# A change to a kernel

A Trainium2 kernel in raw Bass. Each change is traced through the code before it is run; then its result is given, and at the end why.

## The inputs

From the reference program:

~~~python
D_MODEL = 1024
BATCH = 1
SEQ = 128
DEPTH = 2
DEC_BATCH = 1
DEC_SEQ = 1024
PAST_LEN = 128
GRID_W = 64
EPS = 1e-6
D_A = 512
SHORT_K = 3
EMB_DIM = 33
FILT_ORDER = 64
DECAY_TARGET = 1e-2
FAST_DECAY_PCT = 0.3
SLOW_DECAY_PCT = 1.5
MIN_DECAY = math.log(DECAY_TARGET) / SLOW_DECAY_PCT
MAX_DECAY = math.log(DECAY_TARGET) / FAST_DECAY_PCT
N_HEADS_B = 8
Q_RANK = 256
KV_RANK = 256
NOPE_DIM = 64
ROPE_DIM = 32
V_DIM = 64
ROPE_BASE = 10000.0
D_B = N_HEADS_B * V_DIM
QK_DIM = NOPE_DIM + ROPE_DIM
ATTN_SCALE = 1.0 / math.sqrt(QK_DIM)
Q_BLOCK = 128
D_C = 1024
N_GROUPS_C = 8
G_C = D_C // N_GROUPS_C
N_EVEN = (DEPTH + 1) // 2
N_ODD = DEPTH // 2
IN_E = 4 * D_A + Q_RANK + KV_RANK + ROPE_DIM + D_B
SPLIT_E = [3 * D_A, 4 * D_A, 4 * D_A + Q_RANK, 4 * D_A + Q_RANK + KV_RANK, 4 * D_A + Q_RANK + KV_RANK + ROPE_DIM]
kernel_name = 'hybrid_hyena_mla_fnet_prefix_step'
~~~

The reference program's inputs, by name, type and shape:

~~~text
x_prompt: float32 [1, 128, 1024]
x_sample: float32 [1, 1024, 1024]
c: float32 [1, 1024]
cache_ckv: float32 [1, 1, 128, 256]
cache_krope: float32 [1, 1, 128, 32]
c_ctx: float32 [1024]
norm_g: float32 [2, 1024]
w_mod: float32 [2, 1024, 3072]
b_mod: float32 [2, 3072]
w_in_e: float32 [1, 1024, 3104]
conv_w: float32 [1, 3, 1536]
conv_b: float32 [1, 1536]
filt_w1: float32 [1, 33, 64]
filt_b1: float32 [1, 64]
filt_w2: float32 [1, 64, 64]
filt_b2: float32 [1, 64]
filt_w3: float32 [1, 64, 1024]
hyena_skip: float32 [1, 512]
q_norm_g: float32 [1, 256]
kv_norm_g: float32 [1, 256]
w_uq: float32 [1, 256, 768]
w_ukv: float32 [1, 256, 1024]
w_out_e: float32 [1, 1024, 1024]
w_in_o: float32 [1, 1024, 2048]
fnet_w: float32 [1, 8, 128, 128]
w_out_o: float32 [1, 1024, 1024]
final_g: float32 [1024]
~~~

## The kernel

This version passes the check below. Parts that the changes do not touch are left out, as marked.

~~~python
import math
from contextlib import ExitStack
import numpy as np
import concourse.bass as bass
from concourse import mybir
F32 = mybir.dt.float32
F32R = mybir.dt.float32r
ALU = mybir.AluOpType
ACT = mybir.ActivationFunctionType
P = 128
D = 1024
KT = D // P
LS, LP = 1024, 128
TOK = LS + LP
NT = TOK // P
PROMPT = NT - 1
# ... lines 17 to 20 left out
CA = DA // P
# ... lines 22 to 24 left out
HEADS, NOPE, ROPE, VD, RANK = 8, 64, 32, 64, 256
# ... lines 26 to 34 left out
GROUPS = 8
FQ = HALF // 2 + 2
LAT = 2 * RANK + ROPE
R_BMOD, R_NG, R_CW, R_CB, R_SKIP, R_ALL = 0, 48, 64, 100, 112, 116
# ... lines 39 to 42 left out
def build(nc, T):
    ctx = ExitStack()
    with ctx:
# ... lines 46 to 55 left out
        def split(ap, a):
            return ap.rearrange("p (a b) -> p a b", a=a)
        H, H_r = sb("H", 18432, True)
        H2 = 9216
        SCR, SCR_r = sb("SCR", 9600, True)
        WR, WR_r = sb("WR", 5120, True)
        KV, KV_r = sb("KV", 12544, True)
        WX, WX_r = sb("WX", 1024, True)
        KR_, VR = KV[:, 0:7424], KV[:, 7424:12544]
        bank = ctx.enter_context(nc.psum_tensor("bank", [P, 8, 512], F32))
        def banks(b, n, lo, hi):
            return bank[:, b:b + n, :].rearrange("p a n -> p (a n)")[:, lo:hi]
        ident = sb("ident", P)
        ones = sb("ones", P)
# ... lines 70 to 73 left out
        modc = split(sb("modc", 96)[:, :], 48)
        gsc = split(sb("gsc", 32)[:, :], 16)
# ... lines 76 to 89 left out
        ssq = sb("ssq", 3 * NT)
        rstd = sb("rstd", 3 * NT)
# ... lines 92 to 95 left out
        nmax = sb("nmax", 2)
        rsum = sb("rsum", 2)
        rinv = sb("rinv", 2)
# ... lines 99 to 105 stand in the diff
        zz = H[:, H2:H2 + NK * 4 * DA].rearrange("p (k q n) -> p k q n", k=NK, q=4)
# ... lines 107 to 118 stand in the diff
        ga = SCR[:, 3 * TOK:4 * TOK]
        gb = SCR[:, 4 * TOK:5 * TOK]
        f_z = KR_[:, 4864:4864 + TOK]
        f_x = KR_[:, 6144:6144 + TOK]
        f_r = KR_[:, 0:TOK]
        f_h = [split(SCR[:, 1024 * i:1024 * (i + 1)], 2) for i in range(2)]
# ... lines 125 to 131 left out
        ti = [split(m, 4) for m in (WR[:, 0:2048], WR[:, 2048:4096], SCR[:, 0:2048], SCR[:, 2048:4096])]
        qT = [SCR[:, TOK * i:TOK * (i + 1)] for i in range(2)]
        px = [SCR[:, TOK * (2 + i):TOK * (3 + i)] for i in range(2)]
        pT = [split(SCR[:, TOK * (4 + i):TOK * (5 + i)], NT) for i in range(2)]
        sgate = SCR[:, TOK * 6:TOK * 7]
        vpair = split(SCR[:, TOK * 7:TOK * 7 + 10 * P], 10)
# ... lines 138 to 146 stand in the diff
        xg_in = [SCR[:, 4096 + TOK * (2 + i):4096 + TOK * (3 + i)] for i in range(2)]
        w_v = split(WR[:, 0:1024], 2)
        w_q = [split(WR[:, 1024 + 256 * i:1280 + 256 * i], 2) for i in range(2)]
        w_k = [split(WR[:, 1536 + 128 * i:1664 + 128 * i], 2) for i in range(2)]
        rtmp = WR[:, 1792:2176]
# ... lines 152 to 159 stand in the diff
        vall = split(VR[:, :], 10)
        uT = VR[:, 0:TOK]
        sg = VR[:, TOK:2 * TOK]
# ... lines 163 to 170 stand in the diff
        tl = KR_[:, 0:16 * FQ].rearrange("p (n q k) -> p n q k", n=NK, q=4)
        cd = split(KR_[:, 4128:4644], 2)
        tt = split(KR_[:, 4644:5676], 4)
        yt = KR_[:, 5676:6828]
        cg = KR_[:, 6828:7084]
        tlp = split(KR_[:, 7084:7340], 2)
# ... lines 177 to 181 left out
        x_in = sems("x_in", NT)
        x_sq, x_rs, x_n = sem("x_sq"), sem("x_rs"), sem("x_n")
        x_T, h_full, h_hi, h_lo = sem("x_T"), sem("h_full"), sem("h_hi"), sem("h_lo")
# ... lines 185 to 200 left out
        wv_in, wq_in, v_all_mm, v_all_cp = sem("wv_in"), sems("wq_in", 2), sem("v_all_mm"), sem("v_all_cp")
        dg_made, dg_mm, gb_cp = sem("dg_made"), sem("dg_mm"), sem("gb_cp")
        pj_mm, pj_q, pj_k = sem("pj_mm"), sem("pj_q"), sem("pj_k")
        v_pair, pads_made = sem("v_pair"), sem("pads_made")
# ... lines 205 to 207 left out
        wo_in, wo_his, wo_los = sems("wo_in", 2), sem("wo_his"), sem("wo_los")
        y_his, y_los = sem("y_his"), sem("y_los")
        uw_his, uw_los, gw_his, gw_los = sem("uw_his"), sem("uw_los"), sem("gw_his"), sem("gw_los")
        g_mm, g_add = sem("g_mm"), sem("g_add")
        tl_in = sem("tl_in")
        ow_in, fw_in = sems("ow_in", 2), sem("fw_in")
        csw_mm, csw_cp, u_mm, u_cp, gt_mm, gt_cp = (sem(n) for n in ("csw_mm", "csw_cp", "u_mm", "u_cp", "gt_mm", "gt_cp"))
        ab_mm, ab_e, ab_o = sem("ab_mm"), sem("ab_e"), sem("ab_o")
        y_mm, cd_cp, y_rel, y_done = sem("y_mm"), sem("cd_cp"), sem("y_rel"), sem("y_done")
# ... lines 217 to 238 left out
        def _(sp):
# ... lines 240 to 245 left out
            for t in range(NT):
                src = T["x_prompt"] if t == PROMPT else T["x_sample"][t * P:(t + 1) * P, :]
# ... lines 248 to 250 left out
            with sp.Fori(1, 3) as i:
                for s in range(4):
                    src = T["w_mod"][bass.ds(i * 4 + s, 1)].rearrange("a p k n -> p a k n")
# ... lines 254 to 270 left out
            def w_load(j, ahead, used, c):
                src = T["w_in"][j, ahead:CA][bass.ds(c, 1)].rearrange("a p k n -> p a k n")
# ... lines 273 to 280 left out
            for a, b in ((0, 6), (6, 7), (7, 8)):
                sp.dma_start(decay[a] if b == a + 1 else WR[:, 2048:5120], T["decay"][:, a:b, :].rearrange("p t n -> p (t n)")).then_inc(dec_in, 16)
            sp.wait_ge(d_mm, 5 * CA - 1)
            sp.dma_start(decay[PROMPT], T["decay"][:, PROMPT, :]).then_inc(dec_in, 16)
# ... lines 285 to 312 left out
            for h in range(2):
                sp.dma_start(wo_raw[0][:, :, 512 * h:512 * (h + 1)], T["w_oe"][:, :, 512 * h:512 * (h + 1)]).then_inc(wo_in[h], 16)
            with sp.Fori(1, HEADS // 2) as i:
                for s in range(2):
                    sp.wait_ge(pj_mm, i * 14 + (7 * s - 7))
                    sp.dma_start(w_q[s].unsqueeze(1), T["w_q"][bass.ds(i * 2 + s, 1)].rearrange("a p k n -> p a k n")).then_inc(wq_in[s], 16)
                    sp.dma_start(w_k[s].unsqueeze(1), T["w_k"][bass.ds(i * 2 + s, 1)].rearrange("a p k n -> p a k n")).then_inc(wq_in[s], 16)
# ... lines 320 to 338 stand in the diff
                    sp.dma_start(o_raw[j].unsqueeze(1), T["w_io"][j, bass.ds(i, 1)].rearrange("a p k n -> p a k n")).then_inc(ow_in[j], 16)
                    if j == 0:
                        sp.wait_ge(csw_mm, i)
                        sp.dma_start(fw.unsqueeze(1), T["fnet_w"][bass.ds(i, 1)].rearrange("a p n -> p a n")).then_inc(fw_in, 16)
            sp.wait_ge(gt_mm, GROUPS)
            for h in range(2):
                sp.dma_start(wo_raw[1][:, :, 512 * h:512 * (h + 1)], T["w_oo"][:, :, 512 * h:512 * (h + 1)]).then_inc(wo_in[h], 16)
            sp.wait_ge(y_done, GROUPS + 1)
            for t in range(NT):
                sp.dma_start(xo[:, t, :], T["sp_1"][t]).then_inc(x_in[t], 16)
            sp.dma_start(fgb, T["final_g"].partition_broadcast(P)).then_inc(fg_in, 16)
            for t in range(NT):
                sp.wait_ge(out_ready, t + 1)
                dst = T["y_prompt"] if t == PROMPT else T["y_sample"][t * P:(t + 1) * P, :]
                sp.dma_start(dst, xo[:, t, :]).then_inc(st_out, 16)
# ... lines 354 to 356 left out
        def _(pe):
# ... lines 358 to 366 left out
            nc.tensor.transpose(bank[:, 7, P:P + 16], cond_rows[0:16, :], ident[0:16, 0:16]).then_inc(vec_T, 1)
# ... lines 368 to 375 left out
            pe.sem_inc(mr_cp, 4)
            with pe.Fori(0, 3) as i:
                for s in range(4):
                    pe.wait_ge(wm_in[s], i * 16 + 16)
                    pe.wait_ge(mr_cp, i * 4 + (s + 1))
                    product(bank[0:2, s, :], [(cond[:, k, :], wm[s][:, k, :]) for k in range(KT)]).then_inc(wm_used, 1)
            pe.wait_ge(mr_cp, 16)
# ... lines 383 to 401 stand in the diff
            for j in range(2):
                last = nc.tensor.transpose(bank[:, 6, j * P:(j + 1) * P], ckc[:, j * P:(j + 1) * P], ident[:, :])
            last.then_inc(l_T, 1)
# ... lines 405 to 427 left out
            for s in (d_rel[3], d_rel[4], v_rel6, v_rel7):
                pe.sem_inc(s, 1)
# ... lines 430 to 516 left out
            inverse(1, (2, 3))
            for c in range(2, CA):
                pe.wait_ge(i_done, c - 1)
# ... lines 520 to 536 stand in the diff
            with pe.Fori(0, HEADS // 2) as i:
                for s in range(2):
                    def project(s, steps):
                        for n in steps:
# ... lines 541 to 548 left out
                            wt, src, m = (w_q[s], cqT, P) if n < 3 else (w_k[s], keysT, NOPE)
                            a = KS3 * (n % 3) if n < 6 else KEYS
                            w = KS3 if n < 6 else P
                            product(bank[0:m, (3, 4, 5, 1, 0, 2, 3)[n], 0:w], [(wt[:, k, 0:m], src[:, k, a:a + w]) for k in range(2)]).then_inc(pj_mm, 1)
# ... lines 553 to 606 left out
                    if s == 0:
                        project(1, range(3, 5))
                    outputs(NT - 1)
# ... lines 610 to 644 stand in the diff
                    last = nc.tensor.matmul(bank[:, 7, q * P:(q + 1) * P], cg[:, q * P:(q + 1) * P], fw[:, :], start=True, stop=True)
# ... lines 646 to 656 stand in the diff
                    if n >= 2:
                        pe.wait_ge(*((ab_e, g * 3 + n // 2) if n % 2 == 0 else (ab_o, g * 2 + 1)))
                    for m_ in range(2 if n < 4 else 1):
                        t = 2 * n + m_
                        if t < PROMPT:
                            odd, q = divmod(t, NK)
# ... lines 663 to 666 left out
                    last.then_inc(ab_mm, 1)
                pe.wait_ge(ab_e, g * 3 + 3)
                pe.wait_ge(ab_o, g * 2 + 2)
# ... lines 670 to 675 stand in the diff
        def _(act):
            act.wait_ge(vec_T, 1)
            nc.scalar.activation(cond.rearrange("p k g -> p g k"), split(bank[:, 7, P:P + 16], 2), ACT.Silu).then_inc(cond_made, 1)
# ... lines 679 to 703 stand in the diff
                    nc.scalar.copy(y_sl[l][t % 2][0], y_in[l][:, :, t * P:(t + 1) * P]).then_inc(y_his, 1)
# ... lines 705 to 721 stand in the diff
                for s in range(4):
# ... lines 723 to 729 stand in the diff
                    act.wait_ge(d_mm, (c - (j < 3)) * 5 + (used + 1))
                nc.scalar.copy(w_hi[j % 3], w_raw[j % 3]).then_inc(w_his, 1)
            act.wait_ge(l_T, 1)
            nc.scalar.copy(keysT[:, :, 0:P], split(bank[:, 6, 0:2 * P], 2)).then_inc(l_cp, 1)
            for t in range(NT + 1):
                if t < NT:
# ... lines 736 to 738 left out
                    for j in range(2):
                        last = nc.scalar.activation(junk_l[j], bank[:, 2 * (t % 2) + j, 0:RANK], ACT.Square,
                                                    accum_out=ssq2[:, 2 * t + j:2 * t + j + 1])
                    last.then_inc(l_sq, 1)
                if t:
                    act.wait_ge(l_T, t + 1)
                    src = bank[:, 4 + (t - 1) % 2, :].rearrange("p (a k n) -> p a k n", a=2, k=2)
                    nc.scalar.copy(cqT[:, :, (t - 1) * P:t * P], src[:, 0])
                    nc.scalar.copy(keysT[:, :, t * P:(t + 1) * P], src[:, 1]).then_inc(l_cp, 1)
# ... lines 748 to 750 left out
            nc.scalar.copy(kT[1][64:96, :], bank[0:ROPE, 0:3, :].rearrange("p a n -> p (a n)")[:, 0:ALLKEYS]).then_inc(kr_cp, 1)
# ... lines 752 to 754 left out
            for s in (sp_v, sp_x, sp_g):
                act.sem_inc(s, 16)
            def hyena_input(c, last):
                for j, (dst, m0) in enumerate(((u1, 4), (vt, 8), (x0, 0))):
# ... lines 759 to 769 left out
                    nc.scalar.activation(split(dst, 3), bank[:, 3 * (j % 2):3 * (j % 2) + 3, 0:T3], ACT.Identity, scale=col[:, bass.ds(c + (R_CW + 12 + m0), 1)],
                                         bias=col[:, bass.ds(c + (R_CB + m0), 1)]).then_inc(d_mid, 1)
# ... lines 772 to 797 left out
            nc.scalar.copy(split(norm_rows, 2), bank[0:1, 6:8, :]).then_inc(nrm_cp, 1)
            for kt in range(NK):
# ... lines 800 to 805 left out
                nc.scalar.copy(ks, bank[:, 0:4, :]).then_inc(k_cp, 1)
                act.wait_ge(v_mm, kt + 1)
                nc.scalar.copy(vs, bank[:, 4:8, :]).then_inc(v_cp, 1)
# ... lines 809 to 811 left out
            nc.scalar.copy(vs[:, 0:2, :], bank[:, 2:4, :]).then_inc(k_cp, 1)
            for t in range(10):
                act.wait_ge(v_all_mm, t + 1)
                nc.scalar.copy(vall[:, t, :], bank[:, 6 + t % 2, :]).then_inc(v_all_cp, 1)
            with act.Fori(0, HEADS // 2) as i:
                def keys(s):
                    for n in range(4):
                        act.wait_ge(pj_mm, i * 14 + (7 * s + 4 + n))
                        a, w = KS3 * n, KS3 if n < 3 else P
                        nc.scalar.copy(kT[s][0:NOPE, a:a + w], bank[0:NOPE, (1, 0, 2, 3)[n], 0:w]).then_inc(pj_k, 1)
                keys(0)
                for s in range(2):
                    def exps(t):
                        act.wait_ge(s_max, i * 18 + (9 * s + t + 1))
                        b0 = 3 * (t % 2)
                        src, dst = (bank[:, b0:b0 + 3, 0:KS3], split(px[t % 2], 3)) if t < PROMPT else (bank[:, b0, 0:P], px[t % 2][:, 0:P])
                        nc.scalar.activation(dst, src, ACT.Exp, scale=SCALE, bias=nmax[:, t % 2:t % 2 + 1],
                                             accum_out=rsum[:, t % 2:t % 2 + 1]).then_inc(s_exp, 1)
                    exps(0)
                    for t in range(NT):
# ... lines 832 to 834 left out
                        if t < PROMPT:
                            nc.scalar.copy(pT[t % 2][:, 0:7, :].rearrange("p a n -> p (a n)"), banks(6, 2, 0, 7 * P)).then_inc(pt_cp_a, 1)
                            exps(t + 1)
                        else:
                            nc.scalar.copy(pT[t % 2][:, 0, :], bank[:, 6, 0:P]).then_inc(pt_cp_a, 1)
# ... lines 840 to 860 stand in the diff
                    o_split_hi(0, g + 1)
                act.wait_ge(gt_mm, g + 1)
                act.wait_ge(y_done, g + 1)
                nc.scalar.activation(split(sg, 3), bank[:, 3:6, 0:T3], ACT.Silu).then_inc(gt_cp, 1)
                for n in (1, 3):
                    act.wait_ge(ab_mm, g * 5 + (n + 1))
                    nc.scalar.copy(ab[:, 2 * n:2 * n + 2, :], split(bank[:, 7, :], 2)).then_inc(ab_o, 1)
                if not last:
                    o_split_hi(1, g + 1)
# ... lines 870 to 880 stand in the diff
            tscal, stt, tt_ = nc.vector.tensor_scalar, nc.vector.scalar_tensor_tensor, nc.vector.tensor_tensor
            dve.wait_ge(vec_T, 1)
            dve.wait_ge(cond_made, 1)
            link(nc.vector.tensor_copy(col[:, :], bank[:, 7, 0:R_ALL]))
            def modulation():
                dve.wait_ge(mod_T, 1)
                nc.vector.tensor_tensor(modc, split(bank[:, 0, 0:96], 48), col[:, R_BMOD:R_BMOD + 48].unsqueeze(2).broadcast_to([P, 48, 2]),
                                        ALU.add).then_inc(mod_made, 1)
# ... lines 889 to 894 left out
            for n in range(2):
                dve.wait_ge(f_mm, n + 1)
                link(tscal(f_x[0:FO, :], banks(4, 3, 0, TOK)[0:FO], fb[0:FO, n:n + 1], None, ALU.add))
                link(tscal(f_r[0:FO, :], f_x[0:FO, :], 1.0 / (2 * math.pi), MAGIC, ALU.mult, ALU.add))
                link(tscal(f_r[0:FO, :], f_r[0:FO, :], MAGIC, None, ALU.subtract))
                link(stt(f_x[0:FO, :], f_r[0:FO, :], -TWO_PI_HI, f_x[0:FO, :], ALU.mult, ALU.add))
                link(stt(f_x[0:FO, :], f_r[0:FO, :], -TWO_PI_LO, f_x[0:FO, :], ALU.mult, ALU.add))
                tscal(f_x[0:FO, :], f_x[0:FO, :], PI_IN, -PI_IN, ALU.min, ALU.max).then_inc(f_red, 1)
            def normalise(l, dst, src):
# ... lines 904 to 926 stand in the diff
                if t >= 2:
                    dve.wait_ge(l_T, t)
# ... lines 929 to 944 left out
            tt_(krr[:, 1:9, :], krr[:, 1:9, :], krs, ALU.add).then_inc(kr_rot, 1)
            def w_split_lo(j, c):
                dve.wait_ge(w_his, c * 5 + (j + 1))
                tt_(w_lo[j % 3], w_raw[j % 3], w_hi[j % 3].bitcast(F32), ALU.subtract).then_inc(w_los, 1)
            def tap(dst, b, w, right):
                d, ps, r = split(dst, 3), bank[:, b:b + 3, 0:T3], int(right)
                add = lambda o, i: stt(o, i, w, o, ALU.mult, ALU.add)
# ... lines 952 to 959 left out
            def hyena_input(c, final):
                link.loop(c, 3)
                for j, (dst, m0) in enumerate(((u1, 4), (vt, 8), (x0, 0))):
# ... lines 963 to 966 left out
                    if j == 1:
                        dve.wait_ge(d_rel[1], c + 1)
                        tt_(vt, vt, u1, ALU.mult).then_inc(v_ready, 1)
# ... lines 970 to 982 left out
            for t in range(NT):
# ... lines 984 to 989 left out
                tt_(f, bank[:, b:b + 2, :], decay[t].unsqueeze(1).broadcast_to([P, 2, DA]), ALU.mult).then_inc(fh_made, 1)
                dve.wait_ge(fh_made, t + 1)
                if t in (0, PROMPT):
                    dve.wait_ge(fh_mag, t + 1)
                    nc.vector.memset(f[0:1, 1, :], 0.0).then_inc(fh_zero, 1)
                    dve.wait_ge(fh_zero, 1 + t // PROMPT)
                tt_(sd[:, t, 1, :], f[:, 0, :], f[:, 1, :], ALU.subtract).then_inc(sd_diff, 1)
            dve.wait_ge(nrm_T, 1)
            nc.vector.reciprocal(rnorm[:, :], bank[:, 7, 0:2 * CA]).then_inc(nrm_made, 1)
            for kt in range(NK):
# ... lines 1000 to 1009 left out
                tt_(zz[:, kt, 2:4, :], kp[:, 0::2, :], kp[:, 1::2, :], ALU.subtract).then_inc(z_made, 1)
# ... lines 1011 to 1015 left out
            tt_(yp[:, 1, :], kp[:, 2, :], kp[:, 3, :], ALU.add).then_inc(z_made, 1)
            for c in range(CA):
# ... lines 1018 to 1020 left out
                link(tscal(vf, vf, col[:, R_SKIP + c:R_SKIP + c + 1], None, ALU.mult))
                dve.wait_ge(i_mm, c + 1)
                for odd in range(2):
# ... lines 1024 to 1042 stand in the diff
                def queries(s):
                    for n in range(3):
                        dve.wait_ge(pj_mm, i * 14 + (7 * s + 1 + n))
# ... lines 1046 to 1054 left out
                        tt_(qT[s][64:96, a:a + w], qT[s][64:96, a:a + w], rtmp[64:96, 0:w], ALU.add).then_inc(pj_q, 1)
                queries(0)
                for s in range(2):
                    def maxima(t):
                        dve.wait_ge(s_mm, i * 18 + (9 * s + t + 1))
                        b0, m = 3 * (t % 2), t % 2
                        src = bank[:, b0:b0 + 3, 0:KS3] if t < PROMPT else bank[:, b0, 0:P]
                        link(nc.vector.tensor_reduce(amax[:, m:m + 1], src, mybir.AxisListType.XY if t < PROMPT else mybir.AxisListType.X, ALU.max))
                        tscal(nmax[:, m:m + 1], amax[:, m:m + 1], -SCALE, None, ALU.mult).then_inc(s_max, 1)
                    def norm(t):
# ... lines 1065 to 1067 left out
                        tscal(px[m][:, 0:w], px[m][:, 0:w], rinv[:, m:m + 1], None, ALU.mult).then_inc(p_norm, 1)
                    def outputs(t):
                        dve.wait_ge(o_mm, i * 18 + (9 * s + t + 2))
                        r, a = slice(s * VD, (s + 1) * VD), t * P
                        tt_(yT[r, bass.ds(i + CA, 1), a:a + P].rearrange("p a n -> p (a n)"), bank[r, 5 - 3 * (t % 2), KS3:KS3 + P], sgate[r, a:a + P], ALU.mult).then_inc(o_cp, 1)
# ... lines 1073 to 1090 left out
            def out_los(l):
                def y_lo(t):
                    if t >= 2:
                        dve.wait_ge(g_mm, NT * l + t - 1)
                    dve.wait_ge(y_his, NT * l + t + 1)
                    hi, lo = y_sl[l][t % 2]
# ... lines 1097 to 1135 stand in the diff
                    dve.wait_ge(ab_mm, g * 5 + (n + 1))
                    w = 2 if n < 4 else 1
                    nc.vector.tensor_copy(ab[:, 2 * n:2 * n + w, :], split(bank[:, 6, 0:256 * w], w)).then_inc(ab_e, 1)
                if not final:
                    o_split_lo(1, g + 1)
                dve.wait_ge(cd_cp, g + 1)
                for q in range(2):
                    tt_(tt[:, 2 * q, :], bank[:, q, 0:FQ], cd[:, q, :], ALU.add)
                    last = tt_(tt[:, 2 * q + 1, :], bank[:, q, 0:FQ], cd[:, q, :], ALU.subtract)
                link(last)
                tt_(y1T[:, bass.ds(g, 1), LS:TOK].rearrange("p a n -> p (a n)"), bank[:, 7, 0:P], sg[:, LS:TOK], ALU.mult).then_inc(y_rel, 1)
                n = HALF // 2
                tt_(yt[:, 0:n + 1], tt[:, 0, 0:n + 1], tt[:, 2, 0:n + 1], ALU.add)
                tt_(yt[:, 2 * n:n:-1], tt[:, 1, 0:n], tt[:, 3, 0:n], ALU.subtract)
# ... lines 1150 to 1158 stand in the diff
            for t in range(NT):
                dve.wait_ge(x_rs, 2 * NT + t + 1)
                stt(xo[:, t, :], xo[:, t, :], rstd[:, 2 * NT + t:2 * NT + t + 1], fgb, ALU.mult, ALU.mult).then_inc(out_ready, 1)
        @block.gpsimd
        def _(pool):
            link = Chain(pool, pool_done)
# ... lines 1165 to 1167 left out
            nc.gpsimd.memset(ones[:, :], 1.0).then_inc(consts_made, 1)
# ... lines 1169 to 1173 left out
            def row_norms(l):
                for t in range(NT):
                    a = NT * l + t
                    pool.wait_ge(x_sq, a + 1)
                    inverse_root(rstd[:, a:a + 1], ssq[:, a:a + 1], D, 1).then_inc(x_rs, 1)
# ... lines 1179 to 1182 left out
            for t in range(NT):
                pool.wait_ge(fh_made, t + 1)
                if t in (0, PROMPT):
                    pool.wait_ge(fh_zero, 1 + t // PROMPT)
                nc.gpsimd.tensor_tensor(sd[:, t, 0, :], f_h[t % 2][:, 0, :], f_h[t % 2][:, 1, :], ALU.add).then_inc(sd_made, 1)
            pool.wait_ge(sp_g, 16 * (CA + 1))
            for kt in range(NK):
                pool.wait_ge(k_cp, kt + 1)
                nc.gpsimd.tensor_tensor(kp[:, 0:2, :], ks[:, 0:2, :], ks[:, 2:4, :], ALU.add)
                nc.gpsimd.tensor_tensor(kp[:, 2:4, :], ks[:, 0:2, :], ks[:, 2:4, :], ALU.subtract).then_inc(kp_made, 1)
# ... lines 1193 to 1195 left out
            pool.sem_inc(pads_made, 1)
            row_norms(1)
            row_norms(2)
def tables():
    f = np.float32
    out = {}
    def positions(L):
# ... lines 1203 to 1207 left out
        lo, hi = math.log(1e-2) / 1.5, math.log(1e-2) / 0.3
# ... lines 1209 to 1275 left out
def kernel(**inputs):
# ... lines 1277 to 1280 left out
    T = {n: nc.dram_tensor(f"{n}_in", a.shape, F32, kind="ExternalInput").ap() for n, a in arrays.items()}
    for n, shape in OUTS.items():
        T[n] = nc.dram_tensor(f"{n}_out", shape, F32, kind="ExternalOutput").ap()
    for n in SPILLS:
        T[n] = nc.dram_tensor(f"{n}_rows", (CA, P, TOK), F32, kind="Internal").ap()
    T["sp_1"] = nc.dram_tensor("sp_1_rows", (NT, P, D), F32, kind="Internal").ap()
# ... lines 1287 to 1290 left out
~~~

## The check

Each version is built for the chip and then run in the instruction-level simulator with its race detector on. The run must end, and the outputs must be finite and agree with the reference within bounds. A version can fail by a data race, a semaphore race, a deadlock, NaN or inf, wrong values, a read of memory that it has not written, or a refusal by the build. The simulator fills memory that was never written with NaN and refuses most reads of bytes that still belong to an earlier tile. The race detector takes semaphore waits and drains, with what follows from them, as order. Queue order serves between TensorE's matmuls and transposes, except in the row-tile case below; on another engine it does not order a compute instruction's write after an earlier compute instruction's read, whatever the distance. It also counts as data races, when nothing orders them, two engines on one PSUM bank and 32-partition quadrant, reads included; two matmuls from different row tiles of one tiling mode into one bank and quadrant; and two Pool instructions in which different Q7 cores both read or both write the same 16 partitions, the cores being counted from each operand's start partition. A wait on an engine's compute instruction covers its earlier compute instructions. Most reads of SBUF or PSUM bytes last written under another tensor's name are refused, padding included.

## Change 1, to the kernel above

~~~diff
--- before.py
+++ after.py
@@ -99,7 +99,7 @@
         wm = [split(H[:, 4096 * i:4096 * (i + 1)], KT) for i in range(4)]
         mod_rows = KR_[64:66, 0:6 * D]
         hT = [split(H_r[:, a:a + KT * TOK], KT) for a in (0, H2)]
-        h_tmp = [[KR_[:, a + 512 * i:a + 512 * (i + 1)] for i in range(4)] for a in (0, 4132)]
+        h_tmp = [KR_[:, 512 * i:512 * (i + 1)] for i in range(4)]
         w_lat_raw = split(VR[:, 0:KT * LAT], KT)
         w_lat = [split(WR_r[:, 768:5120], KT), split(KV_r[:, 7424:7424 + KT * LAT], KT)]
         sd = H[:, 0:NT * 2 * DA].rearrange("p (t s n) -> p t s n", t=NT, s=2)
@@ -107,12 +107,14 @@
         yT = split(H[:, 0:KT * TOK], KT)
         y1T = split(SCR[:, 0:KT * TOK], KT)
         wo_raw = [split(H[:, a:a + KT * D], KT) for a in (H2, 0)]
-        wo = [[split(KV_r[:, 0:KT * D], KT), split(H_r[:, H2:H2 + KT * D], KT)],
-              [split(H_r[:, KT * D:2 * KT * D], KT), split(H_r[:, 0:KT * D], KT)]]
+        wo_hi = [[KV_r[:, D * k:D * (k + 1)] for k in range(KT)], [H_r[:, D * k:D * (k + 1)] for k in range(KT, 2 * KT)]]
+        wo_lo = [[SCR_r[:, 4096 + D * k:4096 + D * (k + 1)] for k in range(5)] + [WX_r[:, :], WR_r[:, 0:D], WR_r[:, D:2 * D]],
+                 [H_r[:, D * k:D * (k + 1)] for k in range(KT)]]
         y_in = [yT, y1T]
         y_sl = [[[split(m[:, a + 2048 * i + 1024 * j:a + 2048 * i + 1024 * (j + 1)], KT) for j in range(2)] for i in range(2)]
                 for m, a in ((KV_r, KT * D), (WR_r, 0))]
         xs = split(SCR[:, 0:NT * D], NT)
+        xr = [SCR[:, D * i:D * (i + 1)] for i in range(4)]
         u1 = SCR[:, 0:TOK]
         vt = SCR[:, TOK:2 * TOK]
         x0 = SCR[:, 2 * TOK:3 * TOK]
@@ -138,9 +140,9 @@
         w_raw = [split(SCR[:, 5 * TOK + 1024 * i:5 * TOK + 1024 * (i + 1)], KT) for i in range(3)]
         w_lo = [split(SCR_r[:, 5 * TOK + 1024 * i:5 * TOK + 1024 * (i + 1)], KT) for i in range(3)]
         w_hi = [split(m, KT) for m in (WX_r[:, :], WR_r[:, 0:1024], WR_r[:, 1024:2048])]
-        o_raw = [split(WR[:, 1024 * i:1024 * (i + 1)], KT) for i in range(2)]
-        o_lo = [split(WR_r[:, 1024 * i:1024 * (i + 1)], KT) for i in range(2)]
-        o_hi = [split(WR_r[:, 1024 * i:1024 * (i + 1)], KT) for i in (2, 3)]
+        o_raw = [split(WR[:, 1024 * i:1024 * (i + 1)], KT) for i in (0, 2)]
+        o_lo = [split(WR_r[:, 1024 * i:1024 * (i + 1)], KT) for i in (0, 2)]
+        o_hi = [split(WR_r[:, 1024 * i:1024 * (i + 1)], KT) for i in (1, 3)]
         decay = [WR[:, 2048 + DA * t:2048 + DA * (t + 1)] for t in range(6)] + [VR[:, 4608:5120], SCR[:, 8832:8832 + DA], WX[:, 0:DA]]
         tf = [WR[:, 2048 * i:2048 * (i + 1)].rearrange("p (q n k) -> p q n k", q=4, n=NK) for i in range(2)]
         vf_in = [SCR[:, 4096 + TOK * i:4096 + TOK * (i + 1)] for i in range(2)]
@@ -152,8 +154,8 @@
         fw = WR[:, 4096:4224]
         csw = WR[:, 4224:4480]
         gateb = split(LATS[:, :], 2)
-        diag = split(WR[:, 4608:5120], 4)
-        junk = [[m[:, a + 1024 * i:a + 1024 * (i + 1)] for i in range(2)] for m, a in ((H, 16384), (WR, 2048), (H, 16384))]
+        diag = [[WR[:, 4608:5120], m] for m in (WR[:, 4096:4608], VR[:, 4608:5120])]
+        junk = [H[:, 16384 + 1024 * i:16384 + 1024 * (i + 1)] for i in range(2)]
         junk_l = [SCR[:, 256 * i:256 * (i + 1)] for i in range(2)]
         ckc = VR[:, 4352:4608]
         vtm = split(VR[:, 0:NT * DA], NT)
@@ -163,8 +165,6 @@
         ab = split(VR[:, 2304:4608], NT)
         xo = split(KV[:, 0:NT * D], NT)
         fgb = KV[:, 9216:10240]
-        x_res = [xs, xo]
-        gy = [[m[:, a + 1024 * i:a + 1024 * (i + 1)] for i in range(2)] for m, a in ((WR, 0), (KV, 10240))]
         cqT = split(KR_[:, 0:2304], 2)
         keysT = split(KR_[:, 2304:4864], 2)
         kT = [KR_[:, 4864 + 1280 * i:6144 + 1280 * i] for i in range(2)]
@@ -320,19 +320,23 @@
                 sp.wait_ge(o_cp, i * 18 + 1)
                 sp.dma_start(sgate.unsqueeze(1), T["sp_g"][bass.ds(i, 1)].rearrange("a p n -> p a n")).then_inc(sg_in, 16)
             sp.wait_ge(o_cp, NT * HEADS + 1)
-            for t in range(NT):
+            def x_load(t):
                 src = T["x_prompt"] if t == PROMPT else T["x_sample"][t * P:(t + 1) * P, :]
-                sp.dma_start(xs[:, t, :], src).then_inc(x_in[t], 16)
+                sp.dma_start(xr[t % 4], src).then_inc(x_in[t], 16)
+            for t in range(4):
+                x_load(t)
+            sp.dma_start(o_raw[1], T["w_io"][1, 0]).then_inc(ow_in[1], 16)
+            sp.dma_start(fw, T["fnet_w"][0]).then_inc(fw_in, 16)
             for t in range(NT):
                 sp.wait_ge(g_add, t + 1)
-                sp.dma_start(T["sp_1"][t], xs[:, t, :]).then_inc(x_in[t], 16)
+                sp.dma_start(T["sp_1"][t], xr[t % 4]).then_inc(x_in[t], 16)
+                if 4 <= t + 3 < NT:
+                    sp.wait_ge(h_lo, 24 + t)
+                    x_load(t + 3)
             sp.wait_ge(g_mm, NT)
+            sp.dma_start(o_raw[0], T["w_io"][0, 0]).then_inc(ow_in[0], 16)
             for d, s in ((tl, T["tl"]), (cg, T["cg"]), (tlp, T["tlp"])):
                 sp.dma_start(d, s).then_inc(tl_in, 16)
-            sp.wait_ge(x_sq, 2 * NT)
-            for j in range(2):
-                sp.dma_start(o_raw[j], T["w_io"][j, 0]).then_inc(ow_in[j], 16)
-            sp.dma_start(fw, T["fnet_w"][0]).then_inc(fw_in, 16)
             with sp.Fori(1, GROUPS) as i:
                 for j in range(2):
                     sp.wait_ge((u_mm, gt_mm)[j], i)
@@ -383,19 +387,19 @@
             for n in range(48):
                 last = nc.tensor.transpose(bank[:, 0, 2 * n:2 * n + 2], mod_rows[:, n * P:(n + 1) * P], ident[64:66, 64:66])
             last.then_inc(mod_T, 1)
-            def layer_input_T(l, src):
+            def layer_input_T():
                 e = 0
                 for ch, (_, width) in enumerate(CHUNKS):
                     tiles = range(4 * ch, 4 * ch + width // P)
-                    pe.wait_ge(x_n, NT * l + tiles[-1] + 1)
+                    pe.wait_ge(x_n, tiles[-1] + 1)
                     for k in range(KT):
                         if e >= 6:
-                            pe.wait_ge(h_full, 24 * l + e - 5)
+                            pe.wait_ge(h_full, e - 5)
                         for n, t in enumerate(tiles):
-                            last = nc.tensor.transpose(bank[:, 1 + e % 6, n * P:(n + 1) * P], src[:, t, k * P:(k + 1) * P], ident[:, :])
+                            last = nc.tensor.transpose(bank[:, 1 + e % 6, n * P:(n + 1) * P], xs[:, t, k * P:(k + 1) * P], ident[:, :])
                         last.then_inc(x_T, 1)
                         e += 1
-            layer_input_T(0, xs)
+            layer_input_T()
             pe.wait_ge(h_lo, 24)
             pe.wait_ge(wl_lo, 1)
             pe.wait_ge(ckc_in, 16)
@@ -520,17 +524,17 @@
                 inverse(c, range(NK))
             pe.wait_ge(i_done, CA)
             pe.wait_ge(wv_in, 16)
+            def gate_row(l, n, b):
+                pe.wait_ge(dg_made, 4 * l + n + 1)
+                nc.tensor.matmul(bank[:, b, :], ones[:, :], diag[l][n % 2], start=True, stop=True).then_inc(dg_mm, 1)
             for t in range(10):
                 if t >= 2:
                     pe.wait_ge(v_all_cp, t - 1)
                 product(bank[:, 6 + t % 2, :], [(keysT[:, k, t * P:(t + 1) * P], w_v[:, k, :]) for k in range(2)]).then_inc(v_all_mm, 1)
+                if t % 2 and t < 8:
+                    gate_row(0, t // 2, t // 2)
             pe.wait_ge(v_all_cp, 10)
-            def gate_rows(l):
-                for n in range(4):
-                    pe.wait_ge(dg_made, 4 * l + n + 1)
-                    nc.tensor.matmul(bank[:, 6, :], ones[:, :], diag.rearrange("p a b -> p (a b)"), start=True, stop=True).then_inc(dg_mm, 1)
-                pe.wait_ge(gb_cp, 4 * l + 4)
-            gate_rows(0)
+            pe.wait_ge(gb_cp, 4)
             pe.wait_ge(pads_made, 1)
             for m in (pt_cp_a, o_cp, o_mm):
                 pe.sem_inc(m, 1)
@@ -610,35 +614,46 @@
                     if s == 0:
                         project(1, range(5, 7))
             pe.wait_ge(o_cp, NT * HEADS + 1)
+            def next_input_T(t):
+                pe.wait_ge(x_n, NT + t + 1)
+                if t >= 2:
+                    pe.wait_ge(h_full, 24 + t - 1)
+                for k in range(KT):
+                    last = nc.tensor.transpose(bank[:, 6 - 2 * (t % 2) + k // 4, k % 4 * P:(k % 4 + 1) * P], xr[t % 4][:, k * P:(k + 1) * P], ident[:, :])
+                last.then_inc(x_T, 1)
             def out_product(l):
                 for t in range(NT):
                     if t >= 2:
                         pe.wait_ge(g_add, NT * l + t - 1)
+                        pe.wait_ge(x_sq, NT * (l + 1) + t - 1)
                     pe.wait_ge(y_los, NT * l + t + 1)
                     for j in range(2):
                         for k in range(KT):
-                            if t == 0 and k % 2 == 0:
-                                pe.wait_ge(wo_los, 8 * l + 4 * j + k // 2 + 1)
-                            for a, b in ((0, 0), (0, 1), (1, 0)):
-                                last = nc.tensor.matmul(bank[:, 2 * (t % 2) + j, :], y_sl[l][t % 2][a][:, k, :], wo[l][b][:, k, j * 512:(j + 1) * 512],
-                                                        start=(k == 0 and a == b), stop=(k == KT - 1 and a == 1))
+                            if t == 0:
+                                pe.wait_ge(wo_los, 16 * l + 8 * j + k + 1)
+                            for a, w in ((0, wo_hi), (0, wo_lo), (1, wo_hi)):
+                                last = nc.tensor.matmul(bank[:, 2 * (t % 2) + j, :], y_sl[l][t % 2][a][:, k, :], w[l][k][:, j * 512:(j + 1) * 512],
+                                                        start=(k == 0 and a == 0 and w is wo_hi), stop=(k == KT - 1 and a == 1))
                     last.then_inc(g_mm, 1)
+                    if l == 0 and t:
+                        next_input_T(t - 1)
             out_product(0)
-            pe.wait_ge(g_add, NT)
-            gate_rows(1)
-            layer_input_T(1, xs)
-            pe.wait_ge(h_lo, 48)
-            pe.wait_ge(tl_in, 48)
-            pe.sem_inc(gt_cp, 1)
-            pe.sem_inc(y_rel, 1)
-            pe.sem_inc(y_done, 1)
-            with pe.Fori(0, GROUPS) as g:
+            for m in (gt_cp, y_rel, y_done):
+                pe.sem_inc(m, 1)
+            def fourier(g, first=False, final=False):
                 def third(j, n):
+                    if first:
+                        pe.wait_ge(h_lo, 24 + 3 * n + 3)
                     return product3(bank[:, 3 * j + n, 0:T3], [([m[j][:, k, :] for m in (o_hi, o_lo)],
                                                                 [m[:, k, T3 * n:T3 * (n + 1)] for m in hT]) for k in range(KT)])
                 pe.wait_ge(gw_los, g + 1)
                 pe.wait_ge(gt_cp, g + 1)
                 third(1, 0)
+                if first:
+                    pe.wait_ge(h_full, 24 + NT - 1)
+                    third(1, 1)
+                if first:
+                    pe.wait_ge(tl_in, 48)
                 pe.wait_ge(fw_in, g * 16 + 16)
                 pe.wait_ge(y_rel, g + 1)
                 for q in range(2):
@@ -646,11 +661,25 @@
                 last.then_inc(csw_mm, 1)
                 pe.wait_ge(uw_los, g + 1)
                 for n in range(3):
+                    if first and n == 2:
+                        pe.wait_ge(csw_cp, 1)
+                        next_input_T(PROMPT)
                     last = third(0, n)
                 last.then_inc(u_mm, 1)
+                if final:
+                    pe.wait_ge(csw_cp, g + 1)
+                    gate_row(1, 0, 6)
+                    gate_row(1, 1, 7)
                 for n in (1, 2):
-                    last = third(1, n)
+                    if not (first and n == 1):
+                        last = third(1, n)
+                    if final and n == 1:
+                        for m in (2, 3):
+                            pe.wait_ge(gb_cp, 4 + m - 1)
+                            gate_row(1, m, 4 + m)
                 last.then_inc(gt_mm, 1)
+                if final:
+                    pe.wait_ge(gb_cp, 8)
                 pe.wait_ge(u_cp, g + 1)
                 pe.wait_ge(csw_cp, g + 1)
                 for n in range(5):
@@ -670,6 +699,10 @@
                 for q in range(4):
                     product(bank[:, (0, 1, 2, 6)[q], 0:FQ], [(ab[:, n + NK * (q // 2), (q % 2) * P:(q % 2 + 1) * P], tl[:, n, q, :]) for n in range(NK)])
                 product(bank[:, 7, 0:P], [(ab[:, PROMPT, q * P:(q + 1) * P], tlp[:, q, :]) for q in range(2)]).then_inc(y_mm, 1)
+            fourier(0, first=True)
+            with pe.Fori(1, GROUPS - 1) as g:
+                fourier(g)
+            fourier(GROUPS - 1, final=True)
             pe.wait_ge(y_rel, GROUPS + 1)
             out_product(1)
         @block.scalar
@@ -679,25 +712,35 @@
             for n in range(2):
                 act.wait_ge(f_red, n + 1)
                 nc.scalar.activation(f_z[0:FO, :], f_x[0:FO, :], ACT.Sin).then_inc(f_sin, 1)
-            def square(l, t, src):
-                if t >= 2:
-                    act.wait_ge(x_sq, NT * l + t - 1)
-                nc.scalar.activation(junk[l][t % 2], src[:, t, :], ACT.Square, accum_out=ssq[:, NT * l + t:NT * l + t + 1]).then_inc(x_sq, 1)
-            def layer_input(l):
+            def square(l, t, src, dump):
+                nc.scalar.activation(dump, src, ACT.Square, accum_out=ssq[:, NT * l + t:NT * l + t + 1]).then_inc(x_sq, 1)
+            def layer_input():
                 for e in range(24):
                     ch, k = divmod(e, KT)
                     a, w = CHUNKS[ch]
                     grp = ch // 2
-                    act.wait_ge(x_T, 24 * l + e + 1)
+                    act.wait_ge(x_T, e + 1)
                     if e >= 4:
-                        act.wait_ge(h_lo, 24 * l + e - 3)
-                    tmp = h_tmp[l][e % 4][:, 0:w]
-                    nc.scalar.activation(tmp, bank[:, 1 + e % 6, 0:w], ACT.Identity, scale=gsc[:, 8 * l + k, grp:grp + 1],
-                                         bias=modc[:, 24 * l + k, grp:grp + 1]).then_inc(h_full, 1)
+                        act.wait_ge(h_lo, e - 3)
+                    tmp = h_tmp[e % 4][:, 0:w]
+                    nc.scalar.activation(tmp, bank[:, 1 + e % 6, 0:w], ACT.Identity, scale=gsc[:, k, grp:grp + 1],
+                                         bias=modc[:, k, grp:grp + 1]).then_inc(h_full, 1)
                     if e % 2 == 0:
-                        act.wait_ge(h_full, 24 * l + e + 1)
+                        act.wait_ge(h_full, e + 1)
                         nc.scalar.copy(hT[0][:, k, a:a + w], tmp).then_inc(h_hi, 1)
-            def out_his(l, squares_of):
+            def next_input(t):
+                grp = int(t == PROMPT)
+                act.wait_ge(x_T, 24 + t + 1)
+                for k in range(KT):
+                    last = nc.scalar.activation(xr[t % 4][:, k * P:(k + 1) * P], bank[:, 6 - 2 * (t % 2) + k // 4, k % 4 * P:(k % 4 + 1) * P], ACT.Identity,
+                                                scale=gsc[:, 8 + k, grp:grp + 1], bias=modc[:, 24 + k, grp:grp + 1])
+                last.then_inc(h_full, 1)
+                act.wait_ge(h_full, 24 + t + 1)
+                nc.scalar.copy(hT[0][:, :, t * P:(t + 1) * P], split(xr[t % 4], KT)).then_inc(h_hi, 1)
+            def o_split_hi(j, g):
+                act.wait_ge(ow_in[j], g * 16 + 16)
+                nc.scalar.copy(o_hi[j], o_raw[j]).then_inc((uw_his, gw_his)[j], 1)
+            def out_his(l):
                 def y_hi(t):
                     if t >= 2:
                         act.wait_ge(g_mm, NT * l + t - 1)
@@ -705,17 +748,25 @@
                 y_hi(0)
                 for h in range(2):
                     act.wait_ge(wo_in[h], 16 * l + 16)
-                    for k in range(0, KT, 2):
-                        nc.scalar.copy(wo[l][0][:, k:k + 2, 512 * h:512 * (h + 1)], wo_raw[l][:, k:k + 2, 512 * h:512 * (h + 1)]).then_inc(wo_his, 1)
+                    for k in range(KT):
+                        nc.scalar.copy(wo_hi[l][k][:, 512 * h:512 * (h + 1)], wo_raw[l][:, k, 512 * h:512 * (h + 1)]).then_inc(wo_his, 1)
                     if h == 0:
                         y_hi(1)
                 for t in range(NT):
                     if t + 2 < NT:
                         y_hi(t + 2)
-                    squares_of(t)
+                    if l == 0 and t:
+                        next_input(t - 1)
+                    if l == 0 and t == 4:
+                        o_split_hi(1, 0)
+                    act.wait_ge(g_add, NT * l + t + 1)
+                    b = 2 * (t % 2)
+                    square(l + 1, t, split((xr[t % 4], xo[:, t, :])[l], 2), bank[:, b:b + 2, :])
             for t in range(NT):
                 act.wait_ge(x_in[t], 16)
-                square(0, t, xs)
+                if t >= 2:
+                    act.wait_ge(x_sq, t - 1)
+                square(0, t, xs[:, t, :], junk[t % 2])
             act.wait_ge(wlat_in, 16)
             nc.scalar.copy(w_lat[0], w_lat_raw).then_inc(wl_hi, 1)
             with act.Fori(0, 3) as i:
@@ -723,7 +774,7 @@
                     act.wait_ge(wm_used, i * 4 + (s + 1))
                     nc.scalar.copy(mod_rows[:, bass.ds(i * 2048 + s * 512, 512)], bank[0:2, s, :]).then_inc(mr_cp, 1)
             act.wait_ge(mod_made, 2)
-            layer_input(0)
+            layer_input()
             def w_split_hi(j, c, used):
                 act.wait_ge(wr_in[j], c * 16 + 16)
                 if j >= 3 or used == 3:
@@ -840,21 +891,13 @@
                     if s == 0:
                         keys(1)
             act.wait_ge(o_cp, NT * HEADS + 1)
-            def residual_square(l, src):
-                def f(t):
-                    act.wait_ge(g_add, NT * l + t + 1)
-                    square(l + 1, t, src)
-                return f
-            out_his(0, residual_square(0, xs))
-            layer_input(1)
-            def o_split_hi(j, g):
-                act.wait_ge(ow_in[j], g * 16 + 16)
-                nc.scalar.copy(o_hi[j], o_raw[j]).then_inc((uw_his, gw_his)[j], 1)
-            o_split_hi(1, 0)
+            out_his(0)
             o_split_hi(0, 0)
-            def fourier(g, last):
+            def fourier(g, first=False, last=False):
                 act.wait_ge(csw_mm, g + 1)
                 nc.scalar.copy(csw[:, :], bank[:, 7, 0:256]).then_inc(csw_cp, 1)
+                if first:
+                    next_input(PROMPT)
                 act.wait_ge(u_mm, g + 1)
                 nc.scalar.copy(split(uT, 3), bank[:, 0:3, 0:T3]).then_inc(u_cp, 1)
                 if not last:
@@ -870,11 +913,12 @@
                 act.wait_ge(y_mm, g + 1)
                 nc.scalar.copy(cd[:, 0, :], bank[:, 2, 0:FQ])
                 nc.scalar.copy(cd[:, 1, :], bank[:, 6, 0:FQ]).then_inc(cd_cp, 1)
-            with act.Fori(0, GROUPS - 1) as g:
-                fourier(g, False)
-            fourier(GROUPS - 1, True)
+            fourier(0, first=True)
+            with act.Fori(1, GROUPS - 1) as g:
+                fourier(g)
+            fourier(GROUPS - 1, last=True)
             act.wait_ge(y_done, GROUPS + 1)
-            out_his(1, residual_square(1, xo))
+            out_his(1)
         @block.vector
         def _(dve):
             link = Chain(dve, dve_done)
@@ -904,23 +948,23 @@
                 for t in range(NT):
                     dve.wait_ge(x_rs, NT * l + t + 1)
                     tscal(dst[:, t, :], src[:, t, :], rstd[:, NT * l + t:NT * l + t + 1], None, ALU.mult).then_inc(x_n, 1)
-            def layer_input(l):
+            def layer_input():
                 for e in range(24):
                     ch, k = divmod(e, KT)
                     a, w = CHUNKS[ch]
-                    tmp = h_tmp[l][e % 4][:, 0:w]
+                    tmp = h_tmp[e % 4][:, 0:w]
                     if e % 2:
-                        dve.wait_ge(h_full, 24 * l + e + 1)
+                        dve.wait_ge(h_full, e + 1)
                         link(nc.vector.tensor_copy(hT[0][:, k, a:a + w], tmp))
                     else:
-                        dve.wait_ge(h_hi, 12 * l + e // 2 + 1)
+                        dve.wait_ge(h_hi, e // 2 + 1)
                     tt_(hT[1][:, k, a:a + w], tmp, hT[0][:, k, a:a + w].bitcast(F32), ALU.subtract).then_inc(h_lo, 1)
             dve.wait_ge(wl_hi, 1)
             tt_(w_lat[1], w_lat_raw, w_lat[0].bitcast(F32), ALU.subtract).then_inc(wl_lo, 1)
             normalise(0, xs, xs)
             modulation()
             dve.wait_ge(mod_made, 2)
-            layer_input(0)
+            layer_input()
             dve.wait_ge(small_in, 16 * 5)
             for t in range(NT):
                 dve.wait_ge(l_rs, t + 1)
@@ -1024,19 +1068,22 @@
                     stt(vf[:, odd:LS:2], bank[:, 4 - 4 * s + odd, :], rnorm[:, c:c + 1], vf[:, odd:LS:2], ALU.mult, ALU.add)
                 link(stt(vf[:, LS:TOK], bank[:, 4 - 4 * s + 2, 0:P], rnorm[:, CA + c:CA + c + 1], vf[:, LS:TOK], ALU.mult, ALU.add))
                 tt_(yT[:, c, :], vf, xg_in[s], ALU.mult).then_inc(i_done, 1)
-            def gate_rows(l):
-                for n in range(4):
-                    grp, h = divmod(n, 2)
-                    if n:
-                        dve.wait_ge(dg_mm, 4 * l + n)
-                    for a in range(4):
-                        last = tscal(diag[:, a, :], ident[:, :], modc[:, 24 * l + 16 + 4 * h + a, grp:grp + 1], None, ALU.mult)
-                    last.then_inc(dg_made, 1)
-                    dve.wait_ge(dg_mm, 4 * l + n + 1)
-                    nc.vector.tensor_copy(gateb[:, grp, h * 512:(h + 1) * 512], bank[:, 6, :]).then_inc(gb_cp, 1)
+            def gate_diag(l, n):
+                if n >= 2:
+                    dve.wait_ge(dg_mm, 4 * l + n - 1)
+                for a in range(4):
+                    last = tscal(diag[l][n % 2][:, a * P:(a + 1) * P], ident[:, :], modc[:, 24 * l + 16 + 4 * (n % 2) + a, n // 2:n // 2 + 1], None, ALU.mult)
+                last.then_inc(dg_made, 1)
+            def gate_rows(l, b):
+                for n in range(6):
+                    if n >= 2:
+                        dve.wait_ge(dg_mm, 4 * l + n - 1)
+                        nc.vector.tensor_copy(gateb[:, (n - 2) // 2, n % 2 * 512:(n % 2 + 1) * 512], bank[:, b[n - 2], :]).then_inc(gb_cp, 1)
+                    if n < 4:
+                        gate_diag(l, n)
             dve.wait_ge(i_done, CA)
             dve.wait_ge(st_state, 32)
-            gate_rows(0)
+            gate_rows(0, range(4))
             with dve.Fori(0, HEADS // 2) as i:
                 link.loop(i, 2 * (3 + 2 * NT))
                 nc.vector.tensor_copy(vpair, vall[:, :, bass.ds(i * P, P)]).then_inc(v_pair, 1)
@@ -1097,39 +1144,46 @@
                     tt_(lo, y_in[l][:, :, t * P:(t + 1) * P], hi.bitcast(F32), ALU.subtract).then_inc(y_los, 1)
                 y_lo(0)
                 for h in range(2):
-                    for k in range(0, KT, 2):
-                        dve.wait_ge(wo_his, 8 * l + 4 * h + k // 2 + 1)
+                    for k in range(KT):
+                        dve.wait_ge(wo_his, 16 * l + 8 * h + k + 1)
                         a = 512 * h
-                        hi, lo = wo[l]
-                        tt_(lo[:, k:k + 2, a:a + 512], wo_raw[l][:, k:k + 2, a:a + 512], hi[:, k:k + 2, a:a + 512].bitcast(F32), ALU.subtract).then_inc(wo_los, 1)
+                        tt_(wo_lo[l][k][:, a:a + 512], wo_raw[l][:, k, a:a + 512], wo_hi[l][k][:, a:a + 512].bitcast(F32), ALU.subtract).then_inc(wo_los, 1)
                     if h == 0:
                         y_lo(1)
-                x = x_res[l]
                 for t in range(NT):
+                    x = (xr[t % 4], xo[:, t, :])[l]
                     if t + 2 < NT:
                         y_lo(t + 2)
                     grp = int(t == PROMPT)
                     dve.wait_ge(x_in[t], 32 * (l + 1))
                     dve.wait_ge(g_mm, NT * l + t + 1)
                     b = 2 * (t % 2)
-                    g_y = gy[l][t % 2]
-                    link(tt_(split(g_y, 2), bank[:, b:b + 2, :], split(gateb[:, grp, :], 2), ALU.mult))
-                    tt_(x[:, t, :], x[:, t, :], g_y, ALU.add).then_inc(g_add, 1)
-            out_los(0)
-            dve.wait_ge(g_add, NT)
-            gate_rows(1)
-            for t in range(NT):
-                dve.wait_ge(x_rs, NT + t + 1)
-                dve.wait_ge(x_in[t], 48)
-                tscal(xs[:, t, :], xs[:, t, :], rstd[:, NT + t:NT + t + 1], None, ALU.mult).then_inc(x_n, 1)
-            layer_input(1)
+                    y = bank[:, b:b + 2, :]
+                    link(tt_(y, y, split(gateb[:, grp, :], 2), ALU.mult))
+                    tt_(split(x, 2), split(x, 2), y, ALU.add).then_inc(g_add, 1)
+                    if l == 0:
+                        if t:
+                            next_lo(t - 1)
+                        if t == 4:
+                            o_split_lo(1, 0)
+                        dve.wait_ge(x_rs, NT + t + 1)
+                        dve.wait_ge(x_in[t], 48)
+                        tscal(x, x, rstd[:, NT + t:NT + t + 1], None, ALU.mult).then_inc(x_n, 1)
+            def next_lo(t):
+                dve.wait_ge(h_hi, 12 + t + 1)
+                a = slice(t * P, (t + 1) * P)
+                tt_(hT[1][:, :, a], split(xr[t % 4], KT), hT[0][:, :, a].bitcast(F32), ALU.subtract).then_inc(h_lo, 1)
             def o_split_lo(j, g):
                 dve.wait_ge((uw_his, gw_his)[j], g + 1)
                 tt_(o_lo[j], o_raw[j], o_hi[j].bitcast(F32), ALU.subtract).then_inc((uw_los, gw_los)[j], 1)
-            o_split_lo(1, 0)
+            out_los(0)
             o_split_lo(0, 0)
-            def fourier(g, final):
+            def fourier(g, first=False, final=False):
                 link.loop(g, 2)
+                if first:
+                    next_lo(PROMPT)
+                if final:
+                    gate_rows(1, (6, 7, 6, 7))
                 if not final:
                     o_split_lo(0, g + 1)
                 for n in (0, 2, 4):
@@ -1150,9 +1204,10 @@
                 tt_(yt[:, 2 * n + 1:3 * n + 1], tt[:, 1, 1:n + 1], tt[:, 3, 1:n + 1], ALU.add)
                 link(tt_(yt[:, 4 * n - 1:3 * n:-1], tt[:, 0, 1:n], tt[:, 2, 1:n], ALU.subtract))
                 tt_(y1T[:, bass.ds(g, 1), 0:LS].rearrange("p a n -> p (a n)"), yt[:, 0:LS], sg[:, 0:LS], ALU.mult).then_inc(y_done, 1)
-            with dve.Fori(0, GROUPS - 1) as g:
-                fourier(g, False)
-            fourier(GROUPS - 1, True)
+            fourier(0, first=True)
+            with dve.Fori(1, GROUPS - 1) as g:
+                fourier(g)
+            fourier(GROUPS - 1, final=True)
             link.end(GROUPS)
             out_los(1)
             dve.wait_ge(fg_in, 16)
~~~

### Trace

**1. Hunks in order.**
- Layout: one `h_tmp`; `wo_hi`/`wo_lo` per k (KV, H, SCR, WX, WR); ring `xr` of 4 slots in SCR[0:4096]; `o_*` reordered in WR; two-buffer `diag`; `gy` and `x_res` gone.
- SP: ring loads, earlier `o_raw`/`fw`, `x_in`, `h_lo`.
- PE: `gate_row` in banks 0-3 (layer 0) and 6, 7 (layer 1); `next_input_T` in banks 4-7; `wo_los` 16 per layer; `fourier` peeled at both ends.
- ACT: `square` dumps into PSUM; `next_input`; `o_split_hi` moved.
- DVE: gating in place in PSUM; per-tile norm; `next_lo`; gate pipeline.

**2. Ring slots.** `x_load(t + 3)` runs for t = 1..5, so tiles 4..8 are loaded into slots 0,1,2,3,0. Before it comes `sp.wait_ge(h_lo, 24 + t)`, which is `next_lo(t-1)`, the last reader of slot (t-1)%4 = (t+3)%4. The ACT and PE readers precede it through `h_hi` and `x_T`. Per tile, `x_in` goes 16 (layer 0), 32 (ring load), 48 (store of `sp_1`), 64 (reload). DVE waits for 32, 48 and 64 at those points. Tile 0 and tile 8 both work out.

**3. In-place writes to a slot.** `tscal(x, x, rstd...)` overwrites what `square` and the store read. `x_rs` follows `x_sq`, and `x_in[t]` at 48 covers the store. `next_input` overwrites what PE transposed, after `x_T` 24+t+1. The ACT re-read waits on `h_full` 24+t+1.

**4. Is there a cycle at tile t?** PE runs product t, then `next_input_T(t-1)`, needing `x_n` 9+t from DVE's trip t-1. ACT runs `y_hi(t+2)`, `next_input(t-1)`, then waits `g_add` t+1 and squares. DVE adds (`g_add`), runs `next_lo(t-1)`, then waits `x_rs` 9+t+1. The add comes before all of DVE's later waits in the trip, so ACT's square can run. At t=0 nothing from a previous tile is wanted. At t=4 `o_split_hi(1, 0)` needs `ow_in[1]`, issued before the loop. At t=8 SP needs only `g_add` 9. SP's trip t store needs its trip t-1 wait, `h_lo` 24+t-1, already given in DVE's trip t-1. No cycle.

**5. PSUM in the out product.** `tt_(y, y, ...)` and the add each take one PSUM input and one SBUF input, with fp32 output; the Trainium skill's PSUM page permits at most one PSUM tensor input and 4-byte writes. `link` separates the two. ACT's dump waits for `g_add`. Product t waits `x_sq` NT*(l+1)+t-1, which is square t-2, on the same bank pair. Transposes use 6,7 (even) and 4,5 (odd), with `h_full` 24+t-1 showing tile t-2 was read.

**6. Does `hT` overwrite live data?** `hT[0]` tile t replaces `yT` tile t. `y_hi(t)` and `y_lo(t)` precede `x_n`, hence `x_T`, hence ACT's write. `hT[1]` covers `wo_raw[0]` (H[9216:17408]). Queue order does not order DVE's own reads before its later write, but `next_lo` waits on `h_hi`, whose chain starts from DVE's `x_n`, after all `wo_los`.

**7. Split weights.** `wo_lo[0]` uses SCR[4096:9216], WX and WR[0:2048]. SCR held `sgate`, read by DVE itself; `y_lo(0)` waits `y_his`, which follows ACT's wait on the last `o_cp`. `o_raw[1]` and `o_hi[1]` use WR[2048:4096], disjoint. `o_raw[0]` at WR[0:1024] is loaded after `g_mm` 9. `tl`, `cg` and `tlp` overwrite `wo_hi[0]` after that same wait. `wo_lo[1]` exactly matches `wo_raw[1]` row by row; DVE waits `wo_his` 16+8h+k+1 first. `wo_hi[1]` is H[8192:16384], free once `gt_mm` 8 is reached.

**8. First Fourier group.** `third(·, n)` spans tiles 3n..3n+2 and waits `h_lo` 24+3n+3: 27, 30, 33. Bank 3 had square 7: `next_input_T(7)` waited `x_n` 17, beyond `x_sq` 17. Bank 4 needs tile 7 read: `h_full` 32 is waited. Bank 0 raises a question, because product 8 and square 8 used it. `uw_los` 1 comes after DVE's wait for `x_rs` 18, so both are done. The prompt transpose reuses banks 6,7 after `csw_cp` 1. ACT copies `csw` then runs `next_input(PROMPT)`; DVE runs `next_lo(PROMPT)` before anything needing `u_mm`. `third(0, 2)` gets its 33.

**9. y1T over the ring.** Group 0 writes SCR[0:1152], where tile 8 sat. The `ab_mm` wait follows PE's `h_lo` 33, and `x_in` 48 covered the store. Later groups overwrite finished slots.

**10. Gates.** Layer 0: matmuls after t = 1,3,5,7 into banks 0-3; `i_done` 4 precedes, `gb_cp` 4 follows. DVE makes diag 0 and 1, copies 0 after `dg_mm` 1, and remakes buffer 0 after the same value. Layer 1: rows 0,1 in banks 6,7 after `csw_cp` 8; row 2 waits `gb_cp` 5, row 3 waits 6; `ab` products wait 8. `dg_made` reaches 5..8 in the order used. VR[4608:5120] lies past `ab`. The layer-0 gate now sits inside the value loop, while DVE first waits `st_state` 32; the SP lines issuing those stores are left out, so a dependence on a value product cannot be examined.

**11. Peeling.** `link.loop(g, 2)` was already called with an integer for the last group, and each group still has two links. The class is left out. Thresholds use absolute g, and `last` before `gt_mm` is `third(1, 2)` in every form. `y_rel` and `y_done` still receive their one initial increment from PE.

**12. Weighing.** No fault was found in the printed lines. The riskiest new access is the PSUM dump by ACT in banks 0,1 for tile 8 followed by `third(0, 0)`; it closes through `pe.wait_ge(uw_los, g + 1)`, since DVE waited `x_rs` 18 before `o_split_lo(0, 0)`. Remaining doubt lies in left-out SP and Chain lines. The forecast is a pass.

Verdict before the run: it passes the check (chance of passing: 86 in 100).

### Result

The version failed with a data race.

~~~text
RaceCondition: Single-core race (core 0)
READ(KV_55) without proper synchronization with prior op WRITE(KV_55) which is Activation instruction #191, but this READ is only synchronized with Activation instructions through #190.
Prior Instruction I-4621 : ACT TensorCopy wait:S[v_all_mm]>=7 out=[dt.float32@KV_55_set+10496:[[12544, 128], [1, 512]]] in=[dt.float32@bank_set+3072:[[4096, 128], [1, 512]]]  update:S[v_all_cp]++1
Current Instruction I-5619 : DVE TensorCopy out=[dt.float32@SCR_51_set+8064:[[9600, 128], [1, 1280]]] in=[dt.float32@KV_55_set:R[DVE_tmp_5626][[12544, 128], [512, 10], [1, 128]]]  update:S[v_pair]++1
~~~

## Trying a fix

The message says that DVE's `v_pair` copy reads all ten tiles of `vall`, while DVE is ordered after ACT only through #190. ACT's #191 waits for `v_all_mm` 7, so it is t = 6, and KV offset 10496 = 7424 + 6 * 512 agrees. Before the change, PE issued every gate matmul after `pe.wait_ge(v_all_cp, 10)`, so `dg_mm` 4 carried all ten copies to DVE. Now `gate_row(0, t // 2, t // 2)` issues the last one after product t = 7, whose wait was `v_all_cp` 6. DVE therefore knows only copies 0 to 5. The repair must give DVE the count 10 before `nc.vector.tensor_copy(vpair, ...)`. A wait after `gate_rows(0, range(4))` keeps the new gate overlap. The printed layer-1 gate path shows no similar lost order.

~~~diff
--- before.py
+++ after.py
@@ -1085,4 +1085,5 @@
             dve.wait_ge(st_state, 32)
             gate_rows(0, range(4))
+            dve.wait_ge(v_all_cp, 10)
             with dve.Fori(0, HEADS // 2) as i:
                 link.loop(i, 2 * (3 + 2 * NT))
~~~

`v_all_cp` reaches 10 after ACT's t = 9 copy, and no printed line increments it again, so the wait covers every tile that `vpair` reads. It cannot deadlock: ACT needs only `v_all_mm`, and PE's last products need gate diagonals that DVE has already made. The risk is a second fault hidden behind this early stop, in the SCR ring, the peeled Fourier groups or the left-out `Chain`. Recounting those printed waits found none, so a pass is likely. Chance of passing: 85 in 100.

The patched version passed the check.

The run confirms that the race is gone and that no second fault showed, a deadlock or the new uses of `link.loop` included; the patched version was not run on a chip. The one wait cures the fault. It asks for exactly the ten rows that the copy reads, holds DVE for a count that the kernel before the change also made it wait for, through `dg_mm`, and keeps the gate matmuls inside the value loop. No printed place needs the same wait.

## Why change 1 failed

A wait on an engine's compute instruction covers that engine's compute instructions up to the awaited increment, with what the engine had itself waited for by then, and nothing that it waits for later. The check counts order in this way, and the message shows it: through `dg_mm`, DVE is ordered after ACT only up to #190. PE's `pe.wait_ge(v_all_cp, 10)` ahead of the gate matmuls had protected the copy into `vpair` through `dg_mm`. A chip is exposed too (not run): the Trainium skill's architecture page says that engines run in parallel and that unsynchronised access to the same memory is a real hazard. DVE could copy stale value rows.

The trace in hindsight. Step 10 failed. It noted "The layer-0 gate now sits inside the value loop", then turned to `st_state`. It checked the banks and counts of the gate pipeline itself, but did not ask what DVE reads next. The printed `tensor_copy(vpair, vall...)` follows `gate_rows(0, range(4))` with no wait on `v_all_cp` between; setting the 6 copies known at t = 7 against the 10 rows read shows the race before any run.

Step 12 therefore named the wrong access as riskiest: the bank 0 reuse there is ordered as it says, while the `vall` read had no line that closes it. Its statement that no fault was found in the printed lines is an oversight of the same kind, and the remaining doubt did not lie in left-out lines. Among the other counts, `h_lo` 24 + t, `x_n` 17 and `gb_cp` 5 and 6 hold, and the patched version passed with them unchanged.

To carry over. When a producer's instructions are moved ahead of one of its waits, list each engine that waits on their semaphore, directly or through another engine, and check whether its later reads or writes relied on that wait, here DVE's read of all ten `vall` rows through `dg_mm`.
